# A change to a kernel

A Trainium2 kernel in Tile. Each change is traced through the code before it is run; then its result is given, and at the end why.

## The inputs

From the reference program:

~~~python
D_MODEL = 1024
BATCH = 1
SEQ = 512
DEPTH = 2
N_META = 16
N_A = DEPTH // 2
N_B = DEPTH - N_A
N_HEADS = 8
HEAD_DIM = D_MODEL // N_HEADS
D_FF = 2816
CONV_WIDTH = 3
BLOCK = 128
PAD = (-N_META) % BLOCK
LN_EPS = 1e-5
DEEPNORM_ALPHA = (2 * DEPTH) ** 0.25
DEEPNORM_BETA = (8 * DEPTH) ** -0.25
NEG_INF = -1e30
kernel_name = "yoco_shortconv_fox_macaron_deepnorm"
_drawn_inputs = setup_inputs
def setup_inputs(seed: int = 0) -> dict:
    key = jax.random.key(seed)
    ks = jax.random.split(key, 20)
    f32 = jnp.float32
    def nrm(k, shape, scale):
        return jax.random.normal(k, shape, f32) * scale
    d_s = D_MODEL ** -0.5
    f_s = D_FF ** -0.5
    x = nrm(ks[0], (BATCH, SEQ, D_MODEL), 1.0)
    meta = nrm(ks[1], (N_META, D_MODEL), 1.0)
    ffn1_wg = nrm(ks[2], (DEPTH, D_MODEL, D_FF), d_s)
    ffn1_wu = nrm(ks[3], (DEPTH, D_MODEL, D_FF), d_s)
    ffn1_wd = nrm(ks[4], (DEPTH, D_FF, D_MODEL), f_s * DEEPNORM_BETA)
    ffn2_wg = nrm(ks[5], (DEPTH, D_MODEL, D_FF), d_s)
    ffn2_wu = nrm(ks[6], (DEPTH, D_MODEL, D_FF), d_s)
    ffn2_wd = nrm(ks[7], (DEPTH, D_FF, D_MODEL), f_s * DEEPNORM_BETA)
    ln_gain = 1.0 + nrm(ks[8], (DEPTH, 3, D_MODEL), 0.02)
    ln_bias = nrm(ks[9], (DEPTH, 3, D_MODEL), 0.02)
    conv_w_in = nrm(ks[10], (N_A, D_MODEL, 3 * D_MODEL), d_s)
    conv_w = nrm(ks[11], (N_A, CONV_WIDTH, D_MODEL), CONV_WIDTH ** -0.5)
    conv_w_out = nrm(ks[12], (N_A, D_MODEL, D_MODEL), d_s * DEEPNORM_BETA)
    w_k = nrm(ks[13], (D_MODEL, D_MODEL), d_s)
    w_v = nrm(ks[14], (D_MODEL, D_MODEL), d_s * DEEPNORM_BETA)
    w_f = nrm(ks[15], (D_MODEL, N_HEADS), d_s * 0.5)
    kv_w = jnp.concatenate([w_k, w_v, w_f], axis=1)
    f_bias = 3.0 + nrm(ks[16], (N_HEADS,), 0.5)
    attn_w_q = nrm(ks[17], (N_B, D_MODEL, D_MODEL), d_s)
    attn_w_o = nrm(ks[18], (N_B, D_MODEL, D_MODEL), d_s * DEEPNORM_BETA)
    return {"x": x, "meta": meta,
            "ffn1_wg": ffn1_wg, "ffn1_wu": ffn1_wu, "ffn1_wd": ffn1_wd,
            "ffn2_wg": ffn2_wg, "ffn2_wu": ffn2_wu, "ffn2_wd": ffn2_wd,
            "ln_gain": ln_gain, "ln_bias": ln_bias,
            "conv_w_in": conv_w_in, "conv_w": conv_w, "conv_w_out": conv_w_out,
            "kv_w": kv_w, "f_bias": f_bias,
            "attn_w_q": attn_w_q, "attn_w_o": attn_w_o}
def setup_inputs(seed=0):
    import zlib
    import numpy as np
    out = dict(_drawn_inputs(seed))
    spreads = {}
    factors = {'meta': 10.935, 'f_bias': 26.624, 'attn_w_q': 2.986}
    for name, (base, spread) in spreads.items():
        noise = np.random.default_rng([zlib.crc32(name.encode()), seed]).standard_normal(out[name].shape)
        drawn = base * np.exp(spread * noise) if base else spread * noise
        out[name] = __import__('jax').numpy.asarray(drawn.astype(out[name].dtype))
    for name, factor in factors.items():
        out[name] = (out[name] * factor).astype(out[name].dtype)
    return out
~~~

## The kernel

This version passes the check below. Parts that the changes do not touch are left out, as marked.

~~~python
import math
from contextlib import ExitStack
import concourse.bass as bass
import concourse.tile as tile
from concourse import mybir
from concourse.masks import make_identity
from concourse._compat import with_exitstack
F32 = mybir.dt.float32
F32R = mybir.dt.float32r
I32 = mybir.dt.int32
AF = mybir.ActivationFunctionType
ALU = mybir.AluOpType
# ... lines 13 to 15 left out
P = 128
D = 1024
KD = D // P
S = 512
M = 16
T = S + M
FF = 2816
NF = FF // P
H = 8
DEPTH = 2
ALPHA = (2 * DEPTH) ** 0.25
# ... lines 27 to 35 stand in the diff
KH = KD // 2
@with_exitstack
def trunk_kernel(
    ctx: ExitStack,
    tc: tile.TileContext,
    x, meta,
    ffn1_wg, ffn1_wu, ffn1_wd, ffn2_wg, ffn2_wu, ffn2_wd,
    ln_gain, ln_bias, conv_w_in, conv_w, conv_w_out, kv_w, f_bias,
    attn_w_q, attn_w_o, out,
):
    nc = tc.nc
    cpool = ctx.enter_context(tc.tile_pool(name="cpool", bufs=1))
# ... lines 48 to 50 left out
    rawp = ctx.enter_context(tc.tile_pool(name="rawp", bufs=3))
    wp = ctx.enter_context(tc.tile_pool(name="wp", bufs=5))
    gup = ctx.enter_context(tc.tile_pool(name="gup", bufs=8))
    nrm = ctx.enter_context(tc.tile_pool(name="nrm", bufs=1))
    tiny = ctx.enter_context(tc.tile_pool(name="tiny", bufs=2))
    dram = ctx.enter_context(tc.tile_pool(name="dram", bufs=1, space=DRAM))
    psp = ctx.enter_context(tc.tile_pool(name="psp", bufs=8, space=PSUM))
    def psum(name):
        return psp.tile([P, 512], F32, tag="ps", name=name)
    def htile(name, dtype=F32R):
        return hid.tile([P, T], dtype, tag="h", name=name)
    def gtile(name, n=T, dtype=F32):
        return gup.tile([P, T + 2], dtype, tag="g", name=name)[:, :n]
    def xtile(name, dtype=F32R):
        return xp.tile([P, KH, HW], dtype, tag="x", name=name)
    ident = cpool.tile([P, P], F32, name="ident")
# ... lines 67 to 69 left out
    ones_all = cpool.tile([P, P], F32, name="ones_all")
# ... lines 71 to 77 left out
    vecs = cpool.tile([P, 120], F32, name="vecs")
    fbias = cpool.tile([H, 1], F32, name="fbias")
    cqT = cpool.tile([P, 4, H], F32, name="cqT")
    y = act.tile([P, KD, T], F32, name="y")
    k_dram = dram.tile([H, P, T], F32, name="k_dram")
    v_dram = dram.tile([H, P, 5 * P], F32, name="v_dram")
    c_dram = dram.tile([H, T], F32, name="c_dram")
# ... lines 85 to 94 stand in the diff
            a, b = (t[:, :n].rearrange("p (k n) -> p k n", k=shape[0]) for t in (wh, wl))
        nc.scalar.copy(a, src)
        nc.vector.tensor_tensor(b, src, a.bitcast(F32), ALU.subtract)
        return a, b
    class Weights:
        def __init__(self, w_ap, r0, kn, c0, n):
            self.a, self.r0, self.kn, self.c0, self.n = w_ap, r0, kn, c0, n
            self.raw, self.got = {}, {}
        def load(self, m):
            g = m // 2
            if g not in self.raw:
                raw = rawp.tile([P, KD, 256], F32, tag="raw", name="raw")
                self.raw[g] = raw
                c = self.c0 + g * 256
                nc.sync.dma_start(
                    raw[:, :self.kn, :],
                    self.a[self.r0:self.r0 + self.kn * P, c:c + 256].rearrange("(k p) n -> p k n", p=P))
            return self.raw[g]
        def __call__(self, m):
            if m not in self.got:
                raw = self.load(m)
                g = m - m % 2
                if self.kn <= KH:
                    src = raw[:, :self.kn, :].rearrange("p k (j n) -> p j k n", j=2)
                    wh, wl = split_w(src, (2, self.kn, P))
                    for j in range(2):
                        self.got[g + j] = wh[:, j], wl[:, j]
                else:
                    self.got[m] = split_w(
                        raw[:, :self.kn, (m - g) * P:(m - g + 1) * P], (self.kn, P))
# ... lines 125 to 131 stand in the diff
                raw = raw.rearrange("p (j k) n -> p j k n", j=2)
                self.raws[half] = raw
                for j, a in enumerate(self.aps):
                    nc.sync.dma_start(
                        raw[:, j], a[half * KH * P:(half + 1) * KH * P, :].rearrange(
                            "(k p) n -> p k n", p=P))
            return self.raws[half]
        def part(self, m, half):
            return self.load(half)[:, :, :, m * P:(m + 1) * P]
        def sums(self):
            if "s" in self.got:
                return
            s = wp.tile([P, KD * P], F32, tag="ws", bufs=1, name="s")
            s = s.rearrange("p (j k n) -> p j k n", j=2, k=KH)
            self.got["s"] = s
            a11, a21, a22 = self.part(0, 0), self.part(1, 0), self.part(1, 1)
            nc.vector.tensor_tensor(s, a21, a22, ALU.add)
            nc.vector.tensor_tensor(a21, a11, a21, ALU.add)
            nc.vector.tensor_tensor(a11, a11, s, ALU.add)
        def __call__(self, name):
            if name not in self.got:
                if name[0] == "s":
                    self.sums()
                if name == "s4":
# ... lines 156 to 165 stand in the diff
        waiting.append([n, fn])
    def tick():
        for entry in waiting:
            entry[0] -= 1
        due = [fn for n, fn in waiting if n <= 0]
        waiting[:] = [entry for entry in waiting if entry[0] > 0]
        for fn in due:
# ... lines 173 to 176 left out
    def gemms(jobs, ks, start=True, stop=True, chained=False):
        for k in ks:
            for ps, (wh, wl), (rh, rl) in jobs:
                for j, (a, b) in enumerate(((wl, rh), (wh, rl), (wh, rh))):
                    nc.tensor.matmul(
                        ps, lhsT=a[:, k, :], rhs=b(k),
                        start=start and k == ks[0] and j == 0,
                        stop=stop and k == ks[-1] and j == 2, skip_group_check=chained)
                tick()
    def run(units):
        gemms([job for jobs, _ in units for job in jobs], range(KD))
        for _, finish in units:
            finish()
    def split_x(dst_h, dst_l, src32):
        nc.scalar.copy(dst_h, src32)
        nc.vector.tensor_tensor(dst_l, src32, dst_h.bitcast(F32), ALU.subtract)
    class Plain:
        def __init__(self, layer):
            self.layer = layer
            self.q = {}
        def made(self, h, m):
            w = SPAN[self.layer][h][1]
            yv = cols(y, h, self.layer)
            key = (m // KH, h)
            if key not in self.q:
                self.q[key] = xtile("xh"), xtile("xl")
# ... lines 203 to 208 stand in the diff
                (lambda k, i=i: self.q[k // KH, h][i][:, k % KH, :w]) for i in range(2))
    class Mixed:
        def __init__(self, layer):
# ... lines 212 to 251 stand in the diff
        nc.vector.tensor_scalar(
            r.bitcast(I32), v.bitcast(I32), -0.5, 1597463007.0, ALU.mult, ALU.add)
        nc.vector.tensor_tensor(a, r, r, ALU.mult)
        nc.vector.scalar_tensor_tensor(a, a, -0.1875, v, ALU.mult, ALU.mult)
        nc.vector.scalar_tensor_tensor(r, a, 0.5625, r, ALU.add, ALU.mult)
        nc.vector.scalar_tensor_tensor(a, r, 64.0 / 9, r, ALU.mult, ALU.mult)
        nc.vector.tensor_tensor(v, v, a, ALU.mult)
        nc.vector.scalar_tensor_tensor(a, v, -10.0 / 3, v, ALU.add, ALU.mult)
        nc.vector.scalar_tensor_tensor(r, a, 5.0, r, ALU.add, ALU.mult)
# ... lines 261 to 267 stand in the diff
        def pre(self, h, scale):
            yv = cols(y, h, self.layer)
            w = yv.shape[2]
            first = nrm.tile([P, HW], F32R, tag="first", bufs=1, name="first")[:, :w]
            nc.scalar.copy(first, yv[:, 0, :])
            def shift():
                pc = psum("pc")[:, :w]
                nc.tensor.matmul(pc, lhsT=ones_pre, rhs=first, start=True, stop=True)
                if scale is None:
                    cb = pc.unsqueeze(1).broadcast_to([P, KD, w])
                    nc.vector.tensor_tensor(yv, yv, cb, ALU.subtract)
                else:
                    cb = pc.unsqueeze(1).broadcast_to([P, KD - 1, w])
                    nc.vector.tensor_tensor(yv[:, 0, :], yv[:, 0, :], pc, ALU.subtract)
                    nc.vector.scalar_tensor_tensor(
                        yv[:, 1:, :], yv[:, 1:, :], scale, cb, ALU.mult, ALU.subtract)
                self.s2[h] = self.tmp(h, "s2")
                nc.scalar.activation(self.s2[h], yv[:, 0, :], AF.Square)
                for m in self.early.pop(h, ()):
                    self.add(h, m)
            later(6, shift)
        def add(self, h, m):
            if h not in self.s2:
                self.early.setdefault(h, []).append(m)
                return
# ... lines 293 to 300 stand in the diff
        def post(self, h):
# ... lines 302 to 309 stand in the diff
            r, a = self.tmp(h, "r", 1), self.tmp(h, "a", 1)
            rsqrt(v, r, a)
# ... lines 312 to 318 stand in the diff
                for j in range(m, m + 2):
                    c = self.i * KD + j
                    nc.scalar.activation(
                        yv[:, j, :], yv[:, j, :], AF.Identity,
                        scale=vecs[:, c:c + 1], bias=vecs[:, 48 + c:49 + c])
                self.to.made(h, m)
    def lagged(n, head, layer, group=1, tail=0):
        seq = [[(m, h) for m in range(g, min(g + group, head))]
               for h in range(2) for g in range(0, head, group)]
# ... lines 328 to 333 stand in the diff
        else:
# ... lines 335 to 348 stand in the diff
                nc.vector.tensor_tensor(yv[:, m, :], yv[:, m, :], ps, ALU.add)
            if norm:
                if m == 0:
                    norm.pre(h, scale if first else None)
                else:
                    norm.add(h, m)
                if m == KD - 1:
                    later(LAG[h], lambda h=h: norm.post(h))
    class Unit:
        def __init__(self, quads, xs, outs):
            self.quads, self.xs, self.w = quads, xs, xs.w
            self.outs = outs
            self.t = {}
        def bank(self, name):
            self.t[name] = [psum(f"p{name}{j}")[:, :self.w] for j in range(2)]
        def product(self, bank, left, right, start):
            if start:
                self.bank(bank)
            wh, wl = self.quads(left)
            for j in range(2):
                gemms([(self.t[bank][j], (wh[:, j], wl[:, j]), self.xs[right])], range(KH),
                      start=start, chained=True)
        def out(self, j, m, h):
            if (j, m) not in self.t:
                self.t[j, m] = self.outs[j](m)
# ... lines 374 to 387 stand in the diff
            self.product("b", "s2", "t2", False)
            for j in range(2):
                nc.scalar.copy(self.out(j, 0, 1), self.t["b"][j])
        def p7(self):
            self.product("b", "s3", "t3", False)
# ... lines 393 to 419 stand in the diff
            finish(i, u)
            if after:
# ... lines 422 to 456 stand in the diff
            wts = Weights(wd, f0 * P, fn, 0, KD)
            if last and c == len(CHUNKS) - 1:
                last(wts, fn, operands)
                return
            down(layer, wts, fn, operands, c == 0,
# ... lines 462 to 477 stand in the diff
    nc.gpsimd.dma_start(vr[96:120, :], conv_w[0].rearrange("j (m p) -> (j m) p", p=P))
# ... lines 479 to 506 stand in the diff
    def ztile(d, i, name):
        if i not in d:
            if i < 6:
                d[i] = htile(name)
            else:
                t = xtile(name).rearrange("p k c -> p (k c)")
                d[6], d[7] = t[:, :T], t[:, T:2 * T]
        return d[i]
    def conv_u(i, h):
        o, w = SPAN[0][h]
        pc, pv = (psum(n)[:, :w] for n in ("pcc", "pcv"))
        def finish():
            if h == 0:
                us[i] = gtile("us", T + 2)
                nc.gpsimd.memset(us[i][:, 0:2], 0.0)
            cs = gtile("cs", w)
            nc.scalar.copy(cs, pc)
            nc.vector.tensor_tensor(us[i][:, 2 + o:2 + o + w], cs, pv, ALU.mult)
        xo = xc.operands(h)
        return [(pc, w_in[1](i), xo), (pv, w_in[2](i), xo)], finish
    def conv_b(i, h):
        o, w = SPAN[0][h]
        pb = psum("pcb")[:, :w]
        def finish():
            u = us[i]
            tap = lambda j: vecs[:, 96 + j * KD + i:96 + j * KD + i + 1]
            z = gtile("z", w)
            nc.scalar.mul(z, u[:, o:o + w], tap(0))
            for j in (1, 2):
                nc.vector.scalar_tensor_tensor(
                    z, u[:, o + j:o + j + w], tap(j), z, ALU.mult, ALU.add)
            nc.vector.tensor_tensor(z, z, pb, ALU.mult)
            split_x(ztile(zh, i, "zh")[:, o:o + w], ztile(zl, i, "zl")[:, o:o + w], z)
        return [(pb, w_in[0](i), xc.operands(h))], finish
    for part, i, h in (
            (conv_u, 0, 0), (conv_u, 1, 0), (conv_b, 0, 0), (conv_u, 0, 1), (conv_b, 0, 1),
            (conv_u, 1, 1), (conv_b, 1, 0), (conv_b, 1, 1)):
# ... lines 544 to 553 left out
    xs2 = Mixed(0)
    ffn(0, ffn2_wg[0], ffn2_wu[0], ffn2_wd[0], 2, xs1, xs2)
    def turn_v(head, vT):
        vk, vm = gtile("vk", 4 * P), tiny.tile([M, P], F32, tag="vm", name="vm")
        pt = psum("pvt")
        for t in range(4):
            nc.tensor.transpose(
                out=pt[:, t * P:(t + 1) * P], in_=vT[:, t * P:(t + 1) * P], identity=ident)
        nc.vector.tensor_copy(vk, pt)
        pm = psum("pvm")
        nc.tensor.transpose(out=pm[:M, :P], in_=vT[:, 4 * P:T], identity=ident)
        nc.vector.tensor_copy(vm, pm[:M, :P])
        nc.gpsimd.dma_start(
# ... lines 567 to 579 stand in the diff
            return
        fr = tiny.tile([P, KD, H], F32, tag="fr", bufs=1, name="fr")
        nc.gpsimd.dma_start(fr, kv_w[:, 2 * D:2 * D + H].rearrange("(k p) n -> p k n", p=P))
        fh = wp.tile([P, KD * P], F32R, tag="wh", name="fh").rearrange("p (k n) -> p k n", k=KD)
        fl = wp.tile([P, KD * P], F32R, tag="wl", name="fl").rearrange("p (k n) -> p k n", k=KD)
        nc.gpsimd.memset(fh.bitcast(F32), 0.0)
        nc.gpsimd.memset(fl.bitcast(F32), 0.0)
        fn = wp.tile([P, KD * P], F32R, tag="wh", name="fn").rearrange("p (k n) -> p k n", k=KD)
        fm = wp.tile([P, KD * P], F32R, tag="wl", name="fm").rearrange("p (k n) -> p k n", k=KD)
        nc.gpsimd.memset(fn.bitcast(F32), 0.0)
        nc.gpsimd.memset(fm.bitcast(F32), 0.0)
        nc.vector.tensor_copy(fh[:, :, 0:H], fr)
        nc.vector.tensor_tensor(fl[:, :, 0:H], fr, fh[:, :, 0:H].bitcast(F32), ALU.subtract)
        nc.vector.tensor_scalar(fn[:, :, 0:H], fh[:, :, 0:H].bitcast(F32), -1.0, None, ALU.mult)
        nc.vector.tensor_scalar(fm[:, :, 0:H], fl[:, :, 0:H].bitcast(F32), -1.0, None, ALU.mult)
        z, e, q, q2, acc = (gtile(n)[:H] for n in ("z", "e", "q", "q2", "acc"))
# ... lines 596 to 603 stand in the diff
                gemms([(ps, wt, xs2[name])], range(KH), start=n == 0, stop=n == len(parts) - 1)
            nc.vector.tensor_scalar(z[:, o:o + w], ps[:H, :], fbias, None, ALU.add)
        nc.scalar.activation(e, z, AF.Abs)
        nc.scalar.activation(e, e, AF.Exp, scale=-1.0)
        nc.vector.tensor_scalar(q, e, 2.0, None, ALU.add)
        nc.vector.reciprocal(q, q)
# ... lines 610 to 612 left out
        for n in (15, 13, 11, 9, 7, 5, 3):
            nc.vector.scalar_tensor_tensor(acc, acc, 1.0 / n, q2, ALU.add, ALU.mult)
        nc.vector.scalar_tensor_tensor(acc, acc, 1.0, q, ALU.add, ALU.mult)
        nc.vector.tensor_scalar(z, z, 0.0, None, ALU.min)
        nc.vector.scalar_tensor_tensor(z, acc, -2.0, z, ALU.mult, ALU.add)
        nc.vector.memset(e, 1.0)
        nc.vector.tensor_tensor_scan(c_keep, e, z, 0.0, ALU.mult, ALU.add)
# ... lines 620 to 629 stand in the diff
            nc.tensor.transpose(
                out=pt[:, :H], in_=c_keep[:, M + t * P:M + (t + 1) * P], identity=ident[:H, :H])
# ... lines 632 to 638 stand in the diff
    qs, kts, vts, cks, ss, pTs, oh, ol = ({} for _ in range(8))
    def fetch(head):
        kts[head] = gtile("kt")
        nc.sync.dma_start(kts[head], k_dram[head])
        vt, v4 = gtile("vt", 4 * P), tiny.tile([M, P], F32, tag="v4", bufs=4, name="v4")
        vts[head] = vt, v4
# ... lines 645 to 650 left out
    def project(heads, parts):
        def unit(head, part):
            o, w = SPAN[1][part]
            ps = psum("pq")[:, :w]
            def finish():
                if part == 0:
                    qs[head] = htile("q", F32)
                nc.scalar.mul(qs[head][:, o:o + w], ps, QSCALE)
            return [(ps, q_w(head), xq.operands(part))], finish
        run([unit(head, part) for head in heads for part in parts])
    def scores(head):
# ... lines 662 to 665 left out
        for t in range(4):
            n = M + (t + 1) * P
            s = place[t]
            for a, b in ((0, n),) if n <= 512 else ((0, 272), (272, n)):
                ps = psum("psc")[:, :b - a]
                nc.tensor.matmul(
                    ps, lhsT=q[:, M + t * P:M + (t + 1) * P], rhs=kt[:, a:b],
# ... lines 673 to 711 left out
        if head not in d:
# ... lines 713 to 751 left out
    for head in range(3, 7):
# ... lines 753 to 773 left out
    def last(w, kn, operands):
# ... lines 775 to 778 left out
        for h in range(2):
            yv = cols(y, h, 1)
            pt = {}
# ... lines 782 to 792 left out
            def finish(h=h, pt=pt, st=st):
                mv = tiny.tile([P, 2, 2], F32, tag="mv", name="mv")
                for t in range(2):
                    nc.vector.bn_aggr(out=mv[:, t, :], in_=st[:, t, :, :])
                v, r, a = (tiny.tile([P, 2], F32, tag=n, name=n) for n in "vra")
                nc.vector.tensor_scalar(v, mv[:, :, 1], 4 * EPS, None, ALU.add)
                rsqrt(v, r, a)
                for t in range(2):
                    for g in range(2):
                        o = gtile("o", 512)
                        c = slice(g * 512, (g + 1) * 512)
                        nc.vector.scalar_tensor_tensor(
                            o, pt[t, g], mv[:, t, 0:1], gain[:, c], ALU.subtract, ALU.mult)
                        nc.vector.scalar_tensor_tensor(
# ... lines 807 to 815 stand in the diff
        flush()
    ffn(1, ffn2_wg[1], ffn2_wu[1], ffn2_wd[1], 5, xs3, None, last=last)
_INS = [
    "x", "meta", "ffn1_wg", "ffn1_wu", "ffn1_wd", "ffn2_wg", "ffn2_wu", "ffn2_wd",
    "ln_gain", "ln_bias", "conv_w_in", "conv_w", "conv_w_out", "kv_w", "f_bias",
    "attn_w_q", "attn_w_o",
]
_OUTS = [((1, 512, 1024), "float32")]
def kernel(**inputs):
# ... lines 825 to 831 left out
    for name in _INS:
        a = _np.ascontiguousarray(inputs[name])
        arrays[f"in_{name}_dram"] = a
        args.append(nc.dram_tensor(f"in_{name}_dram", a.shape, _mybir.dt.from_np(a.dtype), kind="ExternalInput").ap())
    for i, (shape, dtype) in enumerate(_OUTS):
        dt = _mybir.dt.from_np(_np.dtype(dtype))
        args.append(nc.dram_tensor(f"out_{i}_dram", shape, dt, kind="ExternalOutput").ap())
# ... lines 839 to 841 left out
    got = tuple(r.results[0][f"out_{i}_dram"] for i in range(len(_OUTS)))
    return got[0]
~~~

## The check

Each version is built for the chip and then run in the instruction-level simulator with its race detector on. The run must end, and the outputs must be finite and agree with the reference within bounds. A version can fail by a data race, a semaphore race, a deadlock, NaN or inf, wrong values, a read of memory that it has not written, or a refusal by the build. The simulator fills memory that was never written with NaN and refuses most reads of bytes that still belong to an earlier tile. Tile gives a tile its slot at its first write; tiles of one tag take their slots in the order in which the code first writes them, while other ready work may be reordered; a deadlock over slots is found when the kernel is built.

## Change 1, to the kernel above

~~~diff
--- before.py
+++ after.py
@@ -27,9 +27,10 @@
 EPS = 1e-5
 NEG = -1e30
 QSCALE = 1.0 / math.sqrt(P)
-CHUNKS = ((0, 6), (6, 6), (12, 6), (18, 4))
+CHUNKS = ((0, 4), (4, 6), (10, 6), (16, 6))
 LEAD = 3
-LAG = (6, 20)
+LAG = (5, 7)
+SOON = 600
 AHEAD = 3
 SPAN = (((0, 264), (264, 264)), ((16, 256), (272, 256), (16, 512)))
 HW = 264
@@ -85,10 +86,13 @@
     def cols(t, h, layer):
         o, w = SPAN[layer][h]
         return t[:, :, o:o + w]
-    def split_w(src, shape):
+    def split_w(src, shape, home=None):
         n = math.prod(shape)
-        wh = wp.tile([P, KD * P], F32R, tag="wh", name="wh")
-        wl = wp.tile([P, KD * P], F32R, tag="wl", name="wl")
+        if home:
+            wh, wl = (home(t).rearrange("p k c -> p (k c)")[:, :KD * P] for t in ("wh", "wl"))
+        else:
+            wh = wp.tile([P, KD * P], F32R, tag="wh", name="wh")
+            wl = wp.tile([P, KD * P], F32R, tag="wl", name="wl")
         if len(shape) == 3:
             a, b = (t[:, :n].rearrange("p (j k n) -> p j k n", j=shape[0], k=shape[1]) for t in (wh, wl))
         else:
@@ -125,7 +129,7 @@
             return self.got[m]
     class Quads:
         def __init__(self, aps):
-            self.aps, self.raws, self.got = aps, {}, {}
+            self.aps, self.raws, self.got, self.home = aps, {}, {}, {}
         def load(self, half):
             if half not in self.raws:
                 raw = rawp.tile([P, KD, 256], F32, tag="raw", name="raw")
@@ -156,10 +160,10 @@
                     a12 = self.part(0, 1)
                     nc.vector.tensor_tensor(a12, a12, self.part(0, 0), ALU.add)
                 src = {"a11": lambda: self.part(0, 0), "a12": lambda: self.part(0, 1),
-                       "a22": lambda: self.part(1, 1), "s1": lambda: self.got["s"],
+                       "a21": lambda: self.part(1, 0), "a22": lambda: self.part(1, 1), "s1": lambda: self.got["s"],
                        "s2": lambda: self.part(0, 0), "s3": lambda: self.part(1, 0),
                        "s4": lambda: self.part(0, 1)}[name]()
-                self.got[name] = split_w(src, (2, KH, P))
+                self.got[name] = split_w(src, (2, KH, P), self.home.get(name))
             return self.got[name]
     waiting = []
     def later(n, fn):
@@ -203,6 +207,8 @@
             a, b = self.q[key]
             k = m % KH
             split_x(a[:, k:k + 2, :w], b[:, k:k + 2, :w], yv[:, m:m + 2, :])
+        def sums(self):
+            pass
         def operands(self, h):
             w = SPAN[self.layer][h][1]
             return tuple(
@@ -212,40 +218,44 @@
             self.layer = layer
             self.w = SPAN[layer][0][1]
             self.q = {}
-            self.done = set()
         def tiles(self, name, k):
+            if name == "b12":
+                for t in ("xh", "xl"):
+                    self.q[name, t, k] = htile(t)[:, :2 * self.w].rearrange("p (k c) -> p k c", k=2)
+                return tuple(self.q[name, t, k] for t in ("xh", "xl"))
             if name not in self.q:
                 self.q[name] = xtile("xh"), xtile("xl")
             return tuple(t[:, k:k + 2, :self.w] for t in self.q[name])
+        def part(self, i, j, k):
+            return cols(y, j, self.layer)[:, i * KH + k:i * KH + k + 2, :]
         def made(self, h, m):
-            yv = [cols(y, i, self.layer) for i in range(2)]
-            b = lambda i, j: yv[j][:, i * KH + m % KH:i * KH + m % KH + 2, :]
-            k = m % KH
-            if h == 0 and m < KH:
-                a, c = self.tiles("n11", k)
-                nc.scalar.mul(a, b(0, 0), -1.0)
-                nc.vector.scalar_tensor_tensor(
-                    c, b(0, 0), -1.0, a.bitcast(F32), ALU.mult, ALU.subtract)
-            elif h == 0:
-                split_x(*self.tiles("b21", k), b(1, 0))
-            self.done.add((h, m))
-            if h == 0 or not {(1, k), (1, k + KH)} <= self.done:
-                return
+            i, k = m // KH, m % KH
+            split_x(*self.tiles(f"b{i + 1}{h + 1}", k), self.part(i, h, k))
+        def sums(self):
+            b = self.part
             w = self.w
-            sub = lambda t, p, q: nc.vector.tensor_tensor(t, p, q, ALU.subtract)
             new = lambda n: gtile(n, 2 * w).rearrange("p (k c) -> p k c", k=2)
-            t1, t3, t2 = new("t1"), new("t3"), new("t2")
-            sub(t1, b(0, 0), b(0, 1))
-            split_x(*self.tiles("t1", k), t1)
-            sub(t3, b(0, 1), b(1, 1))
-            sub(t2, b(0, 0), t3)
-            split_x(*self.tiles("t2", k), t2)
-            split_x(*self.tiles("t3", k), t3)
-            t4 = new("t4")
-            sub(t4, b(1, 0), t2)
-            split_x(*self.tiles("t4", k), t4)
-            split_x(*self.tiles("b22", k), b(1, 1))
+            t = {}
+            for k in range(0, KH, 2):
+                t1 = new("t1")
+                nc.vector.tensor_tensor(t1, b(0, 0, k), b(0, 1, k), ALU.subtract)
+                split_x(*self.tiles("t1", k), t1)
+            for k in range(0, KH, 2):
+                t3, t2 = new("t3"), new("t2")
+                nc.vector.tensor_tensor(t3, b(1, 1, k), b(0, 1, k), ALU.subtract)
+                nc.vector.scalar_tensor_tensor(t2, b(0, 0, k), -1.0, t3, ALU.mult, ALU.subtract)
+                split_x(*self.tiles("t2", k), t2)
+                t[k] = t2, t3
+            for k in range(0, KH, 2):
+                split_x(*self.tiles("t3", k), t[k][1])
+            for k in range(0, KH, 2):
+                t4, t2 = new("t4"), t[k][0]
+                nc.vector.scalar_tensor_tensor(t4, t2, -1.0, b(1, 0, k), ALU.mult, ALU.subtract)
+                split_x(*self.tiles("t4", k), t4)
         def __getitem__(self, name):
+            if name == "b12":
+                return tuple(
+                    (lambda k, t=t: self.q["b12", t, k - k % 2][:, k % 2, :]) for t in ("xh", "xl"))
             a, b = self.q[name]
             return (lambda k: a[:, k, :self.w]), (lambda k: b[:, k, :self.w])
     def rsqrt(v, r, a):
@@ -261,7 +271,7 @@
     class Norm:
         def __init__(self, layer, i, eps, to):
             self.layer, self.i, self.eps, self.to = layer, i, eps, to
-            self.s1, self.s2, self.early = {}, {}, {}
+            self.s1, self.s2, self.sq, self.early = {}, {}, {}, {}
         def tmp(self, h, tag, bufs=2):
             w = SPAN[self.layer][h][1]
             return nrm.tile([P, HW], F32, tag=tag, bufs=bufs, name=tag)[:, :w]
@@ -293,8 +303,11 @@
             yv = cols(y, h, self.layer)
             if m == 1:
                 self.s1[h] = self.tmp(h, "s1")
-            sq = self.tmp(h, "sq", 2)
+            sq = self.tmp(h, "sq", 3)
             nc.scalar.activation(sq, yv[:, m, :], AF.Square)
+            if m == KD - 1:
+                self.sq[h] = sq
+                return
             nc.gpsimd.tensor_tensor(
                 self.s1[h], yv[:, 0, :] if m == 1 else self.s1[h], yv[:, m, :], ALU.add)
             nc.gpsimd.tensor_tensor(self.s2[h], self.s2[h], sq, ALU.add)
@@ -302,8 +315,16 @@
             yv = cols(y, h, self.layer)
             w = yv.shape[2]
             pd, pv = psum("pd")[:, :w], psum("pv")[:, :w]
-            nc.tensor.matmul(pd, lhsT=ones_all, rhs=self.s1[h], start=True, stop=True)
-            nc.tensor.matmul(pv, lhsT=ones_all, rhs=self.s2[h], start=True, stop=True)
+            for ps, parts in ((pd, (yv[:, KD - 1, :], self.s1[h])), (pv, (self.sq[h], self.s2[h]))):
+                for n, t in enumerate(parts):
+                    nc.tensor.matmul(ps, lhsT=ones_all, rhs=t, start=n == 0, stop=n == 1)
+            with tc.high_priority(offset=SOON):
+                self.finish(h, pd, pv)
+            if h == 1:
+                self.to.sums()
+        def finish(self, h, pd, pv):
+            yv = cols(y, h, self.layer)
+            w = yv.shape[2]
             v = self.tmp(h, "v", 1)
             nc.scalar.activation(v, pd, AF.Square)
             nc.vector.scalar_tensor_tensor(v, pv, self.eps, v, ALU.add, ALU.subtract)
@@ -312,7 +333,7 @@
             b = self.tmp(h, "b", 1)
             nc.vector.scalar_tensor_tensor(b, pd, -1.0, r, ALU.mult, ALU.mult)
             rb, bb = (t.unsqueeze(1).broadcast_to([P, 2, w]) for t in (r, b))
-            for m in (0, KH, 2, KH + 2):
+            for m in range(0, KD, 2):
                 ym = yv[:, m:m + 2, :]
                 nc.vector.tensor_tensor(ym, ym, rb, ALU.mult)
                 nc.vector.tensor_tensor(ym, ym, bb, ALU.add)
@@ -328,6 +349,26 @@
         for m in range(head, n):
             seq += [[(m, 0)], [(m, 1)]] if layer == 0 or m >= n - tail else [[(m, 2)]]
         return seq
+    def products(seq, w, kn, operands, opened, layer, first=3):
+        ks = list(range(kn - 2)) + [kn - 1, kn - 2]
+        pss = {}
+        def part(m, h, ks, start):
+            if start:
+                pss[m, h] = psum("pd_")[:, :SPAN[layer][h][1]]
+            gemms([(pss[m, h], w(m), operands(h))], ks, start=start, stop=ks[-1] == kn - 2)
+        if opened:
+            first = 0
+        for m, h in seq[:first]:
+            part(m, h, ks[:-1], True)
+        for n, (m, h) in enumerate(seq):
+            if (m, h) in opened:
+                pss[m, h] = opened[m, h]
+                gemms([(pss[m, h], w(m), operands(h))], [kn - 1], start=False)
+            elif n < first:
+                part(m, h, ks[-1:], False)
+            else:
+                part(m, h, ks, True)
+            yield (m, h), pss.pop((m, h))
     def down(layer, w, kn, operands, first, norm, scale, opened=None):
         if norm:
             seq = [(m, h) for g in (range(LEAD), range(LEAD, KD)) for h in range(2) for m in g]
@@ -335,14 +376,8 @@
             seq = [mh for g in lagged(KD, 0, layer) for mh in g]
         if opened:
             seq = [(0, 1), (0, 0), (1, 1)] + [mh for mh in seq if mh not in ((0, 1), (0, 0), (1, 1))]
-        for m, h in seq:
+        for (m, h), ps in products(seq, w, kn, operands, opened or {}, layer):
             yv = cols(y, h, layer)
-            if opened and (m, h) in opened:
-                ps = opened[m, h]
-                gemms([(ps, w(m), operands(h))], [kn - 1], start=False)
-            else:
-                ps = psum("pd_")[:, :yv.shape[2]]
-                gemms([(ps, w(m), operands(h))], range(kn))
             if first and not (norm and m > 0):
                 nc.vector.scalar_tensor_tensor(yv[:, m, :], yv[:, m, :], scale, ps, ALU.mult, ALU.add)
             else:
@@ -374,14 +409,14 @@
             o, w = h * self.w, self.w
             return self.t[j, m][:, o:o + w]
         def p1(self):
-            self.product("b", "a11", "n11", True)
+            self.product("b", "a11", "b11", True)
             for j in range(2):
                 nc.scalar.copy(self.out(j, 0, 0), self.t["b"][j])
         def p2(self):
             self.product("a", "a12", "b21", True)
             for j in range(2):
                 o = self.out(j, 0, 0)
-                nc.vector.tensor_tensor(o, self.t["a"][j], o, ALU.subtract)
+                nc.vector.tensor_tensor(o, self.t["a"][j], o, ALU.add)
         def p5(self):
             self.product("c", "s1", "t1", True)
         def p6(self):
@@ -393,27 +428,44 @@
             for j in range(2):
                 o = self.out(j, 1, 1)
                 nc.scalar.copy(o, self.t["b"][j])
-                nc.vector.tensor_tensor(o, o, self.t["c"][j], ALU.subtract)
+                nc.vector.scalar_tensor_tensor(
+                    o, o, -1.0, self.t["c"][j], ALU.mult, ALU.subtract)
         def p4(self):
             self.product("b", "a22", "t4", False)
         def p3(self):
             self.product("c", "s4", "b22", False)
             for j in range(2):
                 o = self.out(j, 0, 1)
-                nc.vector.tensor_tensor(o, self.t["c"][j], o, ALU.subtract)
-    def run_units(units, finish, after=None):
-        units[0].p1()
-        units[0].p2()
-        for i, u in enumerate(units):
+                nc.vector.tensor_tensor(o, self.t["c"][j], o, ALU.add)
+    class Direct:
+        def __init__(self, quads, xs):
+            self.quads, self.xs, self.w = quads, xs, xs.w
+            quads.home = {"a11": xtile}
+        def half(self, h, finish):
+            ps = {(j, m): psum(f"pc{j}{m}")[:, :self.w] for m in range(2) for j in range(2)}
+            for n in range(2):
+                for m in range(2):
+                    wh, wl = self.quads(f"a{m + 1}{n + 1}")
+                    for j in range(2):
+                        gemms([(ps[j, m], (wh[:, j], wl[:, j]), self.xs[f"b{n + 1}{h + 1}"])],
+                              range(KH), start=n == 0, stop=n == 1, chained=True)
+            for m in range(2):
+                finish(m, h, ps[0, m], ps[1, m])
+    def run_units(units, finish, direct=None, after=None):
+        if direct:
+            for h in range(2):
+                units[0].half(h, direct)
+            if after:
+                after(0)
+        i0 = int(direct is not None)
+        units[i0].p1()
+        units[i0].p2()
+        for i, u in list(enumerate(units))[i0:]:
             nxt = units[i + 1] if i + 1 < len(units) else None
-            if i == 0 and nxt:
-                nxt.p1()
             u.p5()
             u.p6()
-            if i == 0 or not nxt:
-                u.p7()
-            else:
-                u.p7()
+            u.p7()
+            if nxt:
                 nxt.p1()
             u.p4()
             u.p3()
@@ -422,35 +474,42 @@
                 after(i)
             if nxt:
                 nxt.p2()
-    def ffn(layer, wg, wu, wd, ln, xs, to, last=None):
+    def ffn(layer, wg, wu, wd, ln, xs, to, last=None, ready=None, fresh=True):
         norm = Norm(layer, ln, 4 * EPS, to) if not last else None
         o0, w = SPAN[xs.layer][0][0], xs.w
         for c, (f0, fn) in enumerate(CHUNKS):
             hh, hl = {}, {}
-            def finish(i, u, hh=hh, hl=hl):
+            def split_h(j, a, src, hh=hh, hl=hl):
+                if j not in hh:
+                    hh[j], hl[j] = htile("hh"), htile("hl")
+                n = src.shape[1]
+                split_x(hh[j][:, o0 + a:o0 + a + n], hl[j][:, o0 + a:o0 + a + n], src)
+            def finish(i, u, split_h=split_h):
                 g = [u.t[0, m] for m in range(2)]
                 v = [u.t[1, m] for m in range(2)]
-                for m in (1, 0):
-                    j = 2 * i + m
-                    hh[j], hl[j] = htile("hh"), htile("hl")
-                    if m == 1:
-                        nc.scalar.activation(g[1][:, :w], u.t["b"][0], AF.Silu)
-                        nc.scalar.activation(g[1][:, w:2 * w], g[1][:, w:2 * w], AF.Silu)
-                        nc.vector.tensor_tensor(g[1][:, :w], g[1][:, :w], u.t["b"][1], ALU.mult)
-                        nc.vector.tensor_tensor(
-                            g[1][:, w:2 * w], g[1][:, w:2 * w], v[1][:, w:2 * w], ALU.mult)
-                    else:
-                        nc.scalar.activation(g[0][:, :2 * w], g[0][:, :2 * w], AF.Silu)
-                        nc.vector.tensor_tensor(
-                            g[0][:, :2 * w], g[0][:, :2 * w], v[0][:, :2 * w], ALU.mult)
-                    split_x(hh[j][:, o0:o0 + 2 * w], hl[j][:, o0:o0 + 2 * w], g[m][:, :2 * w])
+                nc.scalar.activation(g[1][:, :w], u.t["b"][0], AF.Silu, scale=-1.0)
+                nc.scalar.activation(g[1][:, w:2 * w], g[1][:, w:2 * w], AF.Silu)
+                nc.vector.scalar_tensor_tensor(
+                    g[1][:, :w], u.t["b"][1], -1.0, g[1][:, :w], ALU.mult, ALU.mult)
+                nc.vector.tensor_tensor(g[1][:, w:2 * w], g[1][:, w:2 * w], v[1][:, w:2 * w], ALU.mult)
+                split_h(2 * i + 1, 0, g[1][:, :2 * w])
+                nc.scalar.activation(g[0][:, :2 * w], g[0][:, :2 * w], AF.Silu)
+                nc.vector.tensor_tensor(g[0][:, :2 * w], g[0][:, :2 * w], v[0][:, :2 * w], ALU.mult)
+                split_h(2 * i, 0, g[0][:, :2 * w])
+            def direct(m, h, pg, pu, split_h=split_h):
+                sg = gtile("sg", w)
+                nc.scalar.activation(sg, pg, AF.Silu)
+                nc.vector.tensor_tensor(sg, sg, pu, ALU.mult)
+                split_h(m, h * w, sg)
             units = []
             for i in range(fn // 2):
                 c0 = (f0 + 2 * i) * P
-                units.append(Unit(
-                    Quads([a[:, c0:c0 + 256] for a in (wg, wu)]), xs,
-                    [lambda m: gtile("g"), lambda m: gtile("u")]))
-            run_units(units, finish)
+                q = ready if ready and not (c or i) else Quads([a[:, c0:c0 + 256] for a in (wg, wu)])
+                if c or i or not fresh:
+                    units.append(Unit(q, xs, [lambda m: gtile("g"), lambda m: gtile("u")]))
+                else:
+                    units.append(Direct(q, xs))
+            run_units(units, finish, direct if fresh and c == 0 else None)
             def operands(h, hh=hh, hl=hl):
                 o, w = SPAN[layer][h]
                 return (lambda k: hh[k][:, o:o + w]), (lambda k: hl[k][:, o:o + w])
@@ -462,16 +521,20 @@
                  norm if c == len(CHUNKS) - 1 else None, 2 * ALPHA)
     ctx.enter_context(tc.manual_schedule(engines={mybir.EngineType.PE}))
     xs0 = Mixed(0)
+    first = Quads([a[0][:, :256] for a in (ffn1_wg, ffn1_wu)])
     half = D // 2
     rows = ((0, P), (P, 120), (248, P), (376, P), (504, 8))
     mt = [htile("mt", F32)[:M, :half] for _ in range(2)]
     for j in range(2):
         nc.sync.dma_start(mt[j], meta[:, j * half:(j + 1) * half])
     xt = []
-    for r0, n in rows:
+    for i, (r0, n) in enumerate(rows):
         xt.append([htile("xt", F32)[:n, :half] for _ in range(2)])
         for j in range(2):
             nc.sync.dma_start(xt[-1][j], x[0, r0:r0 + n, j * half:(j + 1) * half])
+        if i == 1:
+            first.load(0)
+    first.load(1)
     vr = gtile("vr", P)[:120]
     nc.gpsimd.dma_start(vr[0:48, :], ln_gain.rearrange("l i (m p) -> (l i m) p", p=P))
     nc.gpsimd.dma_start(vr[48:96, :], ln_bias.rearrange("l i (m p) -> (l i m) p", p=P))
@@ -479,28 +542,30 @@
     nc.gpsimd.dma_start(fbias, f_bias.unsqueeze(1))
     def turn_x(h):
         c0, w = SPAN[0][h]
-        for m0 in (0, KH, 2, KH + 2):
-            for m in (m0, m0 + 1):
-                ps = psum("pt")
-                parts = [(mt, M)] if h == 0 else []
-                parts += [(xt[i], rows[i][1]) for i in ((0, 1) if h == 0 else (2, 3, 4))]
-                o = 0
-                for src, n in parts:
-                    nc.tensor.transpose(
-                        out=ps[:, o:o + n], in_=src[m // KH][:, (m % KH) * P:(m % KH + 1) * P],
-                        identity=ident[:n, :n])
-                    o += n
-                nc.scalar.copy(y[:, m, c0:c0 + w], ps[:, :w])
-            xs0.made(h, m0)
+        for m in range(KD):
+            ps = psum("pt")
+            parts = [(mt, M)] if h == 0 else []
+            parts += [(xt[i], rows[i][1]) for i in ((0, 1) if h == 0 else (2, 3, 4))]
+            o = 0
+            for src, n in parts:
+                nc.tensor.transpose(
+                    out=ps[:, o:o + n], in_=src[m // KH][:, (m % KH) * P:(m % KH + 1) * P],
+                    identity=ident[:n, :n])
+                o += n
+            nc.scalar.copy(y[:, m, c0:c0 + w], ps[:, :w])
+            if m % 2:
+                xs0.made(h, m - 1)
+        if h == 1:
+            xs0.sums()
     def turn_vecs():
         ps = psum("pvec")
         nc.tensor.transpose(out=ps[:, :120], in_=vr, identity=ident[:120, :120])
         nc.vector.tensor_copy(vecs, ps[:, :120])
     turn_x(0)
-    turn_x(1)
+    later(KD, lambda: turn_x(1))
     later(8 * KD, turn_vecs)
     xc = Plain(0)
-    ffn(0, ffn1_wg[0], ffn1_wu[0], ffn1_wd[0], 0, xs0, xc)
+    ffn(0, ffn1_wg[0], ffn1_wu[0], ffn1_wd[0], 0, xs0, xc, ready=first)
     w_in = [Weights(conv_w_in[0], 0, KD, j * D, KD) for j in range(3)]
     zh, zl = {}, {}
     us = {}
@@ -567,13 +632,24 @@
             v_dram[head, :, 0:4 * P].rearrange("p (t d) -> p t d", d=P),
             vk.rearrange("p (t d) -> p t d", d=P))
         nc.gpsimd.dma_start(v_dram[head, 0:M, 4 * P:5 * P], vm)
+    def kv_store(i, m, kT, vT):
+        head = 2 * i + m
+        nc.gpsimd.dma_start(k_dram[head], kT)
+        later(KD, lambda: turn_v(head, vT))
     def kv_done(i, u):
         for j in range(2):
-            nc.scalar.copy(u.out(j, 1, 0), u.t["b"][j])
+            nc.scalar.mul(u.out(j, 1, 0), u.t["b"][j], -1.0)
         for m in range(2):
-            head = 2 * i + m
-            nc.gpsimd.dma_start(k_dram[head], u.t[0, m])
-            later(KD, lambda head=head, vT=u.t[1, m]: turn_v(head, vT))
+            kv_store(i, m, u.t[0, m], u.t[1, m])
+    kv0 = {}
+    def kv_direct(m, h, *pss):
+        o, w = SPAN[0][h]
+        for j, ps in enumerate(pss):
+            if h == 0:
+                kv0[j, m] = htile("kvT", F32)
+            nc.scalar.copy(kv0[j, m][:, o:o + w], ps)
+        if h == 1:
+            kv_store(0, m, kv0[0, m], kv0[1, m])
     c_keep = nrm.tile([H, T], F32, name="c_keep")
     def gates(i):
         if i != 1:
@@ -596,8 +672,8 @@
         low = lambda a, b: (a[:, :KH], b[:, :KH])
         high = lambda a, b: (a[:, KH:], b[:, KH:])
         for h, parts in enumerate((
-                ((low(fn, fm), "n11"), (high(fh, fl), "b21")),
-                ((low(fh, fl), "t3"), (low(fh, fl), "b22"), (high(fh, fl), "b22")))):
+                ((low(fh, fl), "b11"), (high(fh, fl), "b21")),
+                ((low(fn, fm), "t3"), (low(fh, fl), "b22"), (high(fh, fl), "b22")))):
             o, w = SPAN[0][h]
             ps = psum("pf")[:, :w]
             for n, (wt, name) in enumerate(parts):
@@ -620,10 +696,11 @@
         nc.gpsimd.dma_start(c_dram, c_keep)
     kv_units = []
     for i in range(H // 2):
+        q = Quads([kv_w[:, j * D + i * 256:j * D + (i + 1) * 256] for j in range(2)])
         kv_units.append(Unit(
-            Quads([kv_w[:, j * D + i * 256:j * D + (i + 1) * 256] for j in range(2)]), xs2,
-            [lambda m: htile("kT", F32), lambda m: htile("vT", F32)]))
-    run_units(kv_units, kv_done, gates)
+            q, xs2, [lambda m: htile("kT", F32), lambda m: htile("vT", F32)])
+            if i else Direct(q, xs2))
+    run_units(kv_units, kv_done, kv_direct, gates)
     def turn_c():
         for t in range(4):
             pt = psum("pct")
@@ -632,7 +709,7 @@
             nc.vector.tensor_copy(cqT[:, t, :], pt[:, :H])
     later(20 * KD, turn_c)
     xq = Plain(1)
-    ffn(1, ffn1_wg[1], ffn1_wu[1], ffn1_wd[1], 3, xs2, xq)
+    ffn(1, ffn1_wg[1], ffn1_wu[1], ffn1_wd[1], 3, xs2, xq, fresh=False)
     opened = {}
     o_w = Weights(attn_w_o[0], 0, KD, 0, KD)
     q_w = Weights(attn_w_q[0], 0, KD, 0, H)
@@ -807,9 +884,8 @@
                             o, o, r[:, t:t + 1], bias[:, c], ALU.mult, ALU.add)
                         r0 = (2 * h + t) * P
                         nc.sync.dma_start(out[0, r0:r0 + P, c], o)
-            for m in range(KD):
-                ps = psum("pd_")[:, :yv.shape[2]]
-                gemms([(ps, w(m), operands(h))], range(kn))
+            for (m, _), ps in products(
+                    [(m, h) for m in range(KD)], w, kn, operands, {}, 1, 0 if h else 3):
                 nc.vector.tensor_tensor(yv[:, m, :], yv[:, m, :], ps, ALU.add)
                 later(4 + kn * max(0, 3 - m) * h, lambda m=m, turn=turn: turn(m))
             later(KD // 2, finish)
~~~

### Trace

1. Hunks in order.
 - Constants: `CHUNKS` becomes 4,6,6,6, `LAG` becomes (5, 7), `SOON` is new.
 - `split_w`: optional `home`, placing wh/wl in "x" slots instead of "wh"/"wl".
 - `Quads`: `home` dict and "a21".
 - `Plain.sums`: a no-op.
 - `Mixed`: b11 replaces n11, b12 goes into "h" tiles, t2/t3/t4 change sign, new `sums` over "g" tiles.
 - `Norm`: chunk 7 stays out of s1/s2, `sq` gets 3 buffers, `post` has four matmuls, `finish` runs under `high_priority`.
 - `products`: opens three PSUM groups early.
 - `Unit`: signs. `Direct`: new class, four banks per half. `run_units`: reordered.
 - `ffn`: `split_h`, `direct`, `ready`, `fresh`.
 - Start: two early raw loads, `turn_x(1)` deferred by 8 ticks.
 - kv and gates: signs and a direct first unit. `last`: uses `products`.

2. Signs. Old: t3=b12-b22, t2=b11-t3, t4=b21-t2, n11=-b11. New: t3'=b22-b12=-t3. t2' = -b11-t3' = -t2. t4' = -t2'-b21 = t2-b21 = -t4. Every operand fed to bank b (b11, t2', t3', t4') is the negative of the old one, so b flips throughout. Bank c (t1, b22) and bank a (b21) do not flip.

3. Does every reader of b flip?
 - p2: a - o becomes a + o.
 - p3: c - o becomes c + o.
 - p7: o - c becomes -o - c.
 - finish: `AF.Silu, scale=-1.0` and `u.t["b"][1], -1.0`.
 - kv_done: `nc.scalar.mul(..., -1.0)`.
 - gates: part 0 is f·b11+f·b21. Part 1 is fn·t3' + f·b22 = f·(b12-b22)+f·b22 = f·b12, plus the high half.
 All six consumers agree.

4. `Direct.half`: for n=0, "a11" then "a21" against b1{h+1}; for n=1, "a12", "a22" against b2{h+1}. `part(m, half)` takes column block m and K-half `half`, so a{m+1}{n+1} is part(m, n); the new "a21" entry is part(1,0). `start=n == 0` opens each bank once, `stop=n == 1` closes it, and each `psum` tile is a whole 2 KiB bank, so the zero region of one start flag cannot reach another group. No `sums` is called on these quads, so the raw data is not overwritten in place.

5. `home`: an x tile is 4·264=1056 words and 1024 are used; n=2·4·128=1024 fits. Both "xh"-style dtype F32R. a11 is split once, cached in `got`, and read again in half 1. The other three splits hold 3 of 5 "wh" slots, and the next unit's a11 and a12 take the remaining two.

6. Are names present when indexed? `self.xs["b11"]` is looked up at the half(0) call. For xs0, `turn_x(0)` has run. `turn_x(1)` is due after 8 ticks: a11 gives 4+4, so it runs inside half 0 (32 ticks), before "b12" is looked up. After a norm, (7,0) is followed by five h=1 products of several ticks each, above LAG 5. post(1) is due 7 ticks after (7,1), which falls inside half 0, before half(1). For the Plain consumer, the first conv_u run gives 8 ticks on h=0, so 7 suffices. turn_vecs at 64 ticks precedes any use of `vecs` by a norm.

7. b12 layout: each of k=0,2 makes two h tiles of 2w ≤ 528 columns. The lookup `self.q["b12", t, k - k % 2][:, k % 2, :]` maps k=0,1,2,3 to (0,0),(0,1),(2,0),(2,1). All written by `made(1, 0)` and `made(1, 2)`.

8. Could the slots deadlock? "h": chunk 0 now has 8 hidden tiles plus 4 for b12, equal to the 12 of a six-block chunk. At the start mt and xt take 12; b12 comes after turn_x(0) has released mt and xt[0], xt[1]. "x": 14 for Mixed plus 2 for home. The `xp` count is left out. With only 14, t4 would wait for a11, whose last reader is half 1, needing b12 and b22, both written ahead of t4; so no cycle appears. "g": sums writes t1,t1,t3,t2,t3,t2,t4,t4, eight in all, none waiting on PE except possibly t4's split; `sg` can use slots freed by t1 and t3. Hence no closed loop.

9. PSUM: Direct holds 4 banks while post adds pd, pv, six of 8. A steady unit holds b, c and the next b, six; a is freed by p2's vector read. `products` holds 3 plus pc, pd, pv. In `last`, h=0: three opened plus four pt banks is 7, then one freed per finished m; for h=1 `first=0` leaves room beside the four pt banks. Turns at h=1: m=0 at 6+22=28, m=1 at 12+16=28, m=2 at 18+10=28, so turn order is preserved.

10. `products` order for kn=6: ks = 0,1,2,3,5,4. The opening part runs 0,1,2,3,5 with start at 0 and `stop` false (last is 5, not 4); the closing part runs 4, start false, stop true. For kn=4: 0,1,3 then 2. Opened entries only run kn-1, as before, with first=0.

11. Norm: s1 and s2 cover m=0..6; `post` adds yv[:,7,:] and `sq[h]`, so the sums are whole. `finish` rewrites yv[:,7,:] only after that matmul, a tracked dependency. At most both halves hold one sq each, leaving a third rotating. SBUF growth is 264·4=1056 bytes per partition; the total cannot be formed because pool counts are left out.

12. Operand rules: p7's o is SBUF and c PSUM; finish takes b from PSUM and g from SBUF; one PSUM tensor input each, as the Trainium skill's PSUM page requires. Gpsimd reads only SBUF. Shared ordering in DRAM: `kv_store` writes k_dram before fetch, tracked by Tile.

13. Columns: hh is written at o0+h·w for both halves, 0..528 where `xs.layer` is 0 and 16..528 where it is 1, covering SPAN[layer] reads.

14. Forecast: no fault was found. The riskiest new access is half 1 reading b12 from slots filled by a deferred callback; the 8-tick or 7-tick delay against half 0's 32 ticks closes it. What remains is the hidden pool counts and whether `high_priority` with an offset is accepted. A pass is expected.

Verdict before the run: it passes the check (chance of passing: 77 in 100).

### Result

The version deadlocked.

~~~text
DeadlockException: Deadlock detected!
Tile wh_21002 (needed by I-21004, InstTensorCopy from kernel.py::100) is waiting for a slot of tag 'wh' (without tag= or offset=, a tile's tag is its name) of pool 'wp' (bufs=5); all of that tag's slots are held by wh_20866, wh_20886, wh_20908, wh_20940, wh_20974.
If the tiles on a line above must be live at the same time, raise bufs= for their tag or give some of them another tag.
  line 915, in kernel: with _tile.TileContext(nc) as tc:
~~~

## Trying a fix

The message: `wh_21002` is refused while five `wh` tiles hold all of `bufs=5`. The trace's step 1 names the new `CHUNKS`, but no step counts weights in `last`. That function runs all eight `m` for `h=0`, then reads the same `w(m)` again for `h=1`, so every split stays live. With the old last chunk `(18, 4)`, `kn <= KH` packs two blocks per tile: four tiles. The new `(16, 6)` makes one tile per block: eight. The sixth, `m=5`, waits for readers in `h=1`, which PE order puts later. The name spacings 20, 22 and 32 match the three opened products of `last`. `down` with a norm needs at most five. A repair can supply three more homes: Mixed's "x" tiles are dead by then, and `split_w` already accepts `home`.

~~~diff
--- before.py
+++ after.py
@@ -104,5 +104,5 @@
         def __init__(self, w_ap, r0, kn, c0, n):
             self.a, self.r0, self.kn, self.c0, self.n = w_ap, r0, kn, c0, n
-            self.raw, self.got = {}, {}
+            self.raw, self.got, self.home = {}, {}, {}
         def load(self, m):
             g = m // 2
@@ -126,5 +126,5 @@
                 else:
                     self.got[m] = split_w(
-                        raw[:, :self.kn, (m - g) * P:(m - g + 1) * P], (self.kn, P))
+                        raw[:, :self.kn, (m - g) * P:(m - g + 1) * P], (self.kn, P), self.home.get(m))
             return self.got[m]
     class Quads:
@@ -850,4 +850,5 @@
     down(1, o_w, KD, o_operands, True, Norm(1, 4, EPS, xs3), ALPHA, opened)
     def last(w, kn, operands):
+        w.home = dict.fromkeys((5, 6, 7), xtile)
         gain, bias = (
             xtile(n, F32).rearrange("p k c -> p (k c)")[:, :D] for n in ("gain", "bias"))
~~~

Blocks 0 to 4 fill the five `wh` and `wl` slots, and blocks 5 to 7 take six "x" tiles, 768 of 1056 words each. Mixed alone needs fourteen "x" tiles, all last read before `last`, so the slots come free without waiting on `h=1`. If left-out lines keep `gain` and `bias` there, eight are still within fourteen. No pool grows. The hidden SBUF total and any later fault that the deadlock masked remain; a pass is likely. Chance of passing: 80 in 100.

The patched version gave wrong values.

~~~text
output 0 (1, 512, 1024): relative error 4.841e-02 (under 2e-2 is asked for); farthest at (0, 88, 309): -2.834714651107788 for -2.204857349395752
~~~

### A second try, on top of the first

The deadlock is gone, so the first cause held; it hid this second fault. With `first` and a norm, `down` scales only `m=0`; blocks above it get a bare `ps`, and `shift`, due 6 ticks after `pre`, multiplies `yv[:, 1:, :]` by `scale`. At `kn=8`, likely the left-out convolution output call, `shift` used to fire within block 1's eight ticks, before its add. `products` now closes blocks 1 and 2 of `h=0` after one tick each, so their `ps` is scaled too. The worst element fits: column 309 is block 2, and token 88 plus 16 is column 104, in half 0. `shift` can leave out the blocks above 0 already added, which `early` lists exactly, and `down` can scale those itself. That keeps the early opening, unlike `first=0`.

~~~diff
--- before.py
+++ after.py
@@ -288,8 +288,9 @@
                     nc.vector.tensor_tensor(yv, yv, cb, ALU.subtract)
                 else:
-                    cb = pc.unsqueeze(1).broadcast_to([P, KD - 1, w])
-                    nc.vector.tensor_tensor(yv[:, 0, :], yv[:, 0, :], pc, ALU.subtract)
+                    n = 1 + len(self.early.get(h, ()))
+                    cb, cn = (pc.unsqueeze(1).broadcast_to([P, c, w]) for c in (n, KD - n))
+                    nc.vector.tensor_tensor(yv[:, :n, :], yv[:, :n, :], cb, ALU.subtract)
                     nc.vector.scalar_tensor_tensor(
-                        yv[:, 1:, :], yv[:, 1:, :], scale, cb, ALU.mult, ALU.subtract)
+                        yv[:, n:, :], yv[:, n:, :], scale, cn, ALU.mult, ALU.subtract)
                 self.s2[h] = self.tmp(h, "s2")
                 nc.scalar.activation(self.s2[h], yv[:, 0, :], AF.Square)
@@ -379,5 +380,5 @@
         for (m, h), ps in products(seq, w, kn, operands, opened or {}, layer):
             yv = cols(y, h, layer)
-            if first and not (norm and m > 0):
+            if first and not (norm and h in norm.s2):
                 nc.vector.scalar_tensor_tensor(yv[:, m, :], yv[:, m, :], scale, ps, ALU.mult, ALU.add)
             else:
~~~

Before `shift`, `s2` lacks `h`, so blocks 0, 1 and 2 of half 0 are added scaled and enter `early`; `shift` then only subtracts from them and scales the other five. Half 1 has `n=1`, as before. Blocks of a half come in ascending order, so the slice is exact. No slot or bank is added. The risk is that a left-out caller uses `norm.pre` otherwise, or that a further numerical fault remains. Chance of passing: 86 in 100.

The patched version passed the check.

The run confirms both repairs together; the run of the first try had already shown the deadlock gone. Neither edit of the last try was run alone, and the patched version was not run on a chip. It cures the fault: each block is scaled once, and the early opening is kept. Of blocks 0, 1 and 2 only 1 and 2 enter `early`: block 0 goes through `norm.pre`, and the `1 +` in `n` counts it. It gives up nothing of the change. Passing `first=0` to `products` there would also mend it. That the call is the convolution output remains a guess at left-out lines.

## Why change 1 failed

Two rules decide. A slot is free only after the last read of its tile, and under `manual_schedule` PE keeps program order; tiles cached for a second pass that starts only after the first has used them all must therefore all have slots at once. The rule is the message's: all of the tag's slots are held. Before the change, two blocks shared each pair in the last chunk, so the cache fitted.

Second, Tile keeps conflicting accesses in the order in which the code issues them, and a `later` callback issues its instructions when its ticks run out. Whether an add stands before or after a rescale in place is therefore settled by tick counts, and no race is reported: the order is kept, but it is the wrong one. Formerly every product outside `opened` ran all its ticks between two adds, and at `kn=8` against the 6 of `shift` that kept the rescale ahead of the next add to the same half.

On a chip. The build stops while the instructions are being ordered, so no program exists and nothing reaches a chip.

The trace in hindsight. Step 8 asked "Could the slots deadlock?" and counted only "h", "x" and "g" before concluding "Hence no closed loop". Tag "wh" was counted in step 5 alone, for `Direct`. Step 9 examined `last` for PSUM banks and turn order, and step 10 ran kn = 6 for the k order, but neither asked how many weight tiles `last` keeps. `bufs=5` and the branch `if self.kn <= KH` were printed.

Steps 6 and 11 missed the second fault. Step 6 counted ticks for `turn_x`, `post` and `turn_vecs` but not for `later(6, shift)`, although `products` shortens the gap between two adds. Step 11 found the sums whole without asking which blocks `shift` scales. In the patched version `shift` only subtracts from the blocks already added, and `down` has scaled those itself, so the count no longer decides the values.

Step 14's "no fault was found" and its remaining risks missed both. Step 6 also miscounted the first `conv_u` run as 8 ticks: `tick()` stands inside the loop over jobs and `conv_u` returns two jobs, so it gives at least 16; its conclusion that 7 suffices still stands.

To carry over. When a change alters the size of a chunk or which chunk comes last, recount for each consumer the cached weight tiles that must live until their second read, including any branch on that size, against the slots of their tag. When it shortens the ticks between two steps, recheck every delayed callback that had to come between them.
